# Normalised trunk layer: projections, short convolutions, chunked state-space scan, output norm

A Trainium2 kernel in Tile, and a series of changes to it. Each change is traced through the code, then its result is given.

The kernel normalises `x`, transposes it with TensorE, and splits each operand of the input, `a`, `s` and output projections into an F32R high part and a low remainder, so that three matmuls stand for one product. The input projection runs as 44 pairs of output tiles, each formed from seven Strassen-style block products; weights are fetched five items ahead and split about three items ahead through the tags `raw`, `whi` and `wlo`. Finished pairs are gated or convolved by steps which, from the fourth pair on, are filed in `later`, while the chunked state-space scan is threaded between the same items as the list `micro`. Results pass through DRAM tiles to the `a` and `s` products, the output projection and the last layer norm. Data and slot waits are generated from the recorded tile accesses, and `pin` adds scheduling edges that keep each engine in code order for the projection items from `START` on.

## The inputs

The reference program's inputs, by name, type and shape:

~~~text
x: float32 [1, 1024, 1024]
ln_in_g: float32 [1024]
ln_in_b: float32 [1024]
w_in: float32 [1, 1024, 11296]
conv_a_w: float32 [1, 3, 1024]
w_a_out: float32 [1, 1024, 1024]
conv_s_w: float32 [1, 4, 3072]
conv_s_b: float32 [1, 3072]
dt_bias: float32 [1, 32]
a_log: float32 [1, 32]
d_skip: float32 [1, 32]
norm_s_g: float32 [1, 2048]
w_s_out: float32 [1, 2048, 1024]
w_o: float32 [1, 1024, 1024]
ln_g: float32 [1, 1024]
ln_b: float32 [1, 1024]
~~~

## The kernel

This version passes the check below.

~~~python
from contextlib import ExitStack
import concourse.bass as bass
import concourse.tile as tile
from concourse import mybir
from concourse._compat import with_exitstack
F32 = mybir.dt.float32
F32R = mybir.dt.float32r
AF = mybir.ActivationFunctionType
ALU = mybir.AluOpType
PSUM = bass.MemoryType.PSUM
P = 128
L = 1024
D = 1024
KT = D // P
HALF = 512
NCH = 8
H = 32
G = 4
HD = 64
HG = 4
ALPHA = 2.0 ** 0.25
EPS = 1e-5
T_U, T_B, T_C, T_ZA, T_ZS, T_X, T_BM, T_CM, T_GA, T_GS = 0, 8, 16, 24, 32, 48, 64, 68, 72, 80
C_CW, C_CB, C_CA, C_LG, C_LB, C_NG, C_D = 0, 96, 120, 144, 152, 160, 176
@with_exitstack
def trunk_kernel(ctx: ExitStack, tc: tile.TileContext, x, w_in, w_dt, w_a, w_s, w_o, par, con,
                 dt_bias, a_log, ln_in_g, ln_in_b, ln_g, ln_b, out):
    nc = tc.nc
    V, S, Gp, PE, SP = nc.vector, nc.scalar, nc.gpsimd, nc.tensor, nc.sync
    def dram(name, n):
        return [tc.dram_tile([P, L], F32, name=f"{name}{j}") for j in range(n)]
    yag_d, sgs_d, sga_d, ya_d, res_d = (dram(n, KT) for n in ("yag_d", "sgs_d", "sga_d", "ya_d", "res_d"))
    xg_d, gat_d, zs_d = ([tc.dram_tile([P, 4, L], F32, name=f"{n}{g}") for g in range(G)] for n in ("xg_d", "gat_d", "zs_d"))
    bc_d = [tc.dram_tile([P, 2, L], F32, name=f"bc_d{g}") for g in range(G)]
    cum_d = tc.dram_tile([H, L], F32, name="cum_d")
    ecum_d = tc.dram_tile([H, L], F32, name="ecum_d")
    ssq_d = [tc.dram_tile([1, L], F32, name=f"ssq_d{g}") for g in range(G)]
    rst_d = [tc.dram_tile([1, L], F32, name=f"rst_d{g}") for g in range(G)]
    cst = ctx.enter_context(tc.tile_pool(name="cst", bufs=1))
    con_t = cst.tile([P, 512], F32, name="con_t")
    ident, upper, slow, ones = (con_t[:, i * P:(i + 1) * P] for i in range(4))
    par_t = cst.tile([P, 192], F32, name="par_t")
    def pc(col):
        return par_t[:, col:col + 1]
    eps_t = cst.tile([P, 1], F32, name="eps_t")
    V.memset(eps_t, EPS)
    mv_t = cst.tile([P, NCH, 2], F32, name="mv_t")
    rs_t = cst.tile([P, NCH], F32, name="rs_t")
    nb_t = cst.tile([P, NCH], F32, name="nb_t")
    dt_t = cst.tile([P, H, NCH], F32, name="dt_t")
    cum_t = cst.tile([P, H, NCH], F32, name="cum_t")
    dte_t = cst.tile([P, H, NCH], F32, name="dte_t")
    cdec_t = cst.tile([P, H, NCH], F32, name="cdec_t")
    def rsqrt(pool, r, v, n, tag):
        ve = pool.tile([P, n], F32, tag=tag + "a", name=tag + "a")
        q = pool.tile([P, n], F32, tag=tag + "b", name=tag + "b")
        S.activation(q, v, AF.Sqrt, bias=eps_t, scale=1.0)
        V.tensor_scalar(ve, v, EPS, -0.5, ALU.add, ALU.mult)
        V.reciprocal(r, q)
        if n == 1:
            V.scalar_tensor_tensor(q, r, ve, r, ALU.mult, ALU.mult)
        else:
            V.tensor_tensor(q, r, r, ALU.mult)
            V.tensor_tensor(q, q, ve, ALU.mult)
        V.scalar_tensor_tensor(r, q, 1.5, r, ALU.add, ALU.mult)
    def finish_stats(pool, st, mv, rs, nb, tag):
        V.bn_aggr(mv, st)
        rsqrt(pool, rs, mv[:, 1:2], 1, tag)
        V.scalar_tensor_tensor(nb, mv[:, 0:1], -1.0, rs, ALU.mult, ALU.mult)
    def sub_split(lo, full, hi, eng):
        return eng.tensor_tensor(lo, full, hi.bitcast(F32), ALU.subtract)
    def flat(t):
        return t.rearrange("p k f -> p (k f)")
    seen, behind = [None], {}
    def pin(keep):
        traced, new = nc.cur_bb.bb.instructions, []
        for ins in reversed(traced):
            if ins is seen[0]:
                break
            new.append(ins)
        seen[0] = traced[-1]
        for ins in reversed(new if keep else []):
            if ins.engine in behind:
                tc.add_manual_dep(ins, behind[ins.engine].name,
                                  mybir.DependencyInfo(mybir.DependencyClass.NoSync, mybir.DependencyReason.DATA),
                                  reason="pin")
            behind[ins.engine] = ins
    hp = tc.alloc_tile_pool(name="hp", bufs=1, side="right", reuse_waits="tile")
    ap = ctx.enter_context(tc.tile_pool(name="A", bufs=1, reuse_waits="tile"))
    pa = ctx.enter_context(tc.tile_pool(name="PA", bufs=1, space=PSUM, reuse_waits="tile"))
    est = tc.alloc_tile_pool(name="E", bufs=1, reuse_waits="tile")
    def unit(i, name):
        return hp.tile([P, 2, HALF], F32R, tag=f"q{i}", name=name)
    def full_unit(i, name):
        return hp.tile([P, L], F32, tag=f"q{i}", name=name)
    def otile(name):
        return ap.tile([P, L], F32, tag="O", name=name, bufs=4)
    def cv(name):
        return ap.tile([P, L], F32, tag="cv", name=name, bufs=2)
    def rawt(name):
        return ap.tile([P, HALF], F32, tag="raw", name=name, bufs=8)
    def bank(tag, name):
        return pa.tile([P, HALF], F32, tag=tag, name=name, bufs={"U": 2, "yy": 2}.get(tag, 1))
    B = {}
    PLACE = {"t2": 0, "t1": 1, "t3": 2, "t4": 3}
    def b_unit(n, k):
        i = 4 * k + PLACE[n] if n in PLACE else 16 + 4 * ("b11", "b21", "b22").index(n) + k
        B[n, k] = unit(i, f"{n}_{k}")
        return B[n, k]
    POST = [16 + k for k in range(4)] + [20 + k for k in range(4)]
    POST += [4 * k + PLACE[n] for n in ("t2", "t1", "t3", "t4") for k in range(4)] + [24 + k for k in range(4)]
    n_post = [0]
    def post_unit(name):
        n_post[0] += 1
        return unit(POST[(n_post[0] - 1) % 28], name)
    PROD = {1: ("a11", "b11"), 2: ("a12", "b21"), 3: ("s4", "b22"), 4: ("a22", "t4"),
            5: ("s1", "t1"), 6: ("s2", "t2"), 7: ("s3", "t3")}
    def xp(i):
        return ("cv", T_X + 2 * i, T_X + 2 * i + 1)
    def zp(i):
        return ("zs", T_ZS + 2 * i, T_ZS + 2 * i + 1)
    conv_pairs = [(("uc", T_U + i, T_C + i), ("bz", T_B + i, T_ZA + i)) for i in range(KT)]
    gates = [("ga", T_GA + 2 * i, T_GA + 2 * i + 1) for i in range(4)]
    gates += [("gs", T_GS + 2 * i, T_GS + 2 * i + 1) for i in range(4)]
    EARLY = 3
    pairs = [zp(0), zp(1), ("cv", T_BM, T_CM), xp(0), gates[0], xp(1)]
    group_at = {0: len(pairs) - 1}
    for g in range(1, G):
        pairs += [("cv", T_BM + g, T_CM + g), *conv_pairs[2 * g - 2], xp(2 * g), zp(2 * g), *conv_pairs[2 * g - 1],
                  xp(2 * g + 1), zp(2 * g + 1)]
        group_at[g] = len(pairs) - 1
    pairs += [gates[1], *conv_pairs[6], gates[2], gates[3], *conv_pairs[7], gates[4], gates[5], gates[6], gates[7]]
    NP = len(pairs)
    assert NP == 44
    items = [("p", p, j) for p in range(EARLY) for j in (1, 2)]
    items += [("p", p, j) for j in (3, 6, 5, 7, 4) for p in range(EARLY)]
    late = None
    for p in range(EARLY, NP):
        items += [("p", p, 1)] + ([late] if late else []) + [("p", p, j) for j in (2, 6, 5, 7, 4)]
        late = ("p", p, 3)
    items.append(late)
    items += [("a", j, kh) for j in range(KT) for kh in range(2)]
    items += [("s", g, j) for g in range(G) for j in range(KT)]
    LA, LF = 3, 5
    raws, s1s, ops = {}, {}, {}
    def fetch(n):
        if n >= len(items) or items[n][:2] in raws or items[n] in raws:
            return
        kind, i, j = items[n]
        if kind == "p":
            blocks = {}
            for w in ("a11", "a12", "a21", "a22"):
                k0 = (int(w[2]) - 1) * HALF
                r = est.tile([P, HALF], F32, name=f"e{i}_{w}") if i < 2 else rawt(f"raw{i}_{w}")
                SP.dma_start(r, w_in[pairs[i][int(w[1])], :, k0:k0 + HALF])
                blocks[w] = r
            raws[kind, i] = blocks
        else:
            r = rawt(f"raw_{kind}{i}_{j}")
            SP.dma_start(r, w_a[i, :, j * HALF:(j + 1) * HALF] if kind == "a" else
                         w_s[4 * i + j // 2, :, j % 2 * HALF:(j % 2 + 1) * HALF])
            raws[items[n]] = r
    def combine(p):
        if p in s1s:
            return
        r = raws["p", p]
        s1, s2 = (est.tile([P, HALF], F32, name=f"e{n}_{p}") if p < 2 and n == "s1" else
                  r["a11"] if p < 2 else ap.tile([P, HALF], F32, tag=n, name=f"{n}_{p}") for n in ("s1", "s2"))
        Gp.tensor_tensor(s1, r["a21"], r["a22"], ALU.add)
        if p < 2:
            Gp.tensor_tensor(r["a21"], r["a11"], r["a21"], ALU.subtract)
            Gp.tensor_tensor(s2, s1, r["a11"], ALU.subtract)
        else:
            Gp.tensor_tensor(s2, s1, r["a11"], ALU.subtract)
            Gp.tensor_tensor(r["a21"], r["a11"], r["a21"], ALU.subtract)
        s1s[p] = {"s1": s1, "s3": r["a21"], "s2": s2}
    def combine_last(p):
        if "s4" in s1s[p]:
            return
        a12 = raws["p", p]["a12"]
        Gp.tensor_tensor(a12, a12, s1s[p]["s2"], ALU.subtract)
        s1s[p]["s4"] = a12
    def source(n):
        kind, i, j = items[n]
        if kind != "p":
            return raws[items[n]]
        which = PROD[j][0]
        if which[0] == "s":
            combine(i)
            if which == "s4":
                combine_last(i)
            return s1s[i][which]
        return raws["p", i][which]
    his = {}
    def prep_hi(n, eng=None):
        if n >= len(items) or n in his:
            return
        fetch(n)
        src = source(n)
        kind, i, j = items[n]
        hi = his[n] = ap.tile([P, 4, P], F32R, tag="whi", name=f"whi{kind}{i}_{j}", bufs=LA + 1)
        if eng is None:
            S.activation(flat(hi), src, AF.Copy)
        else:
            eng.tensor_copy(flat(hi), src)
    def prep_lo(n):
        if n >= len(items) or n in ops:
            return None
        kind, i, j = items[n]
        lo = ap.tile([P, 4, P], F32R, tag="wlo", name=f"wlo{kind}{i}_{j}", bufs=LA)
        ops[n] = his[n], lo
        return sub_split(flat(lo), source(n), flat(his[n]), V)
    def prep(n, eng=None):
        prep_hi(n, eng)
        return prep_lo(n)
    xs = []
    for s in range(NCH):
        xt = full_unit(s, f"x{s}")
        SP.dma_start(xt, x[s * P:(s + 1) * P, :])
        xs.append(xt)
        if s == 3:
            SP.dma_start(con_t, con)
            SP.dma_start(par_t, par)
            wdt_raw = rawt("wdt_raw")[:, :KT * H].rearrange("p (k h) -> p k h", k=KT)
            SP.dma_start(wdt_raw, w_dt)
            fetch(0)
    db_t, al_t = (cdec_t.rearrange("p h c -> p (h c)")[:, i * H:(i + 1) * H] for i in range(2))
    SP.dma_start(db_t, dt_bias.partition_broadcast(P))
    SP.dma_start(al_t, a_log.partition_broadcast(P))
    wdt = est.tile([P, KT, 2 * H], F32R, name="wdt")
    warm = rawt("warm")
    dT = [rawt("dT0"), rawt("dT1")]
    V.memset(warm, 0.0)
    wps = bank("c4", "warm")
    for i in range(7):
        PE.matmul(wps, lhsT=warm[:, :P], rhs=warm, start=True, stop=True)
    last = {}
    def q(eng, f):
        if eng in last:
            with tc.issue_after(last[eng].ins):
                ins = f()
        else:
            ins = f()
        last[eng] = ins
        return ins
    lst = {}
    def stats(s, i):
        if i == 0:
            lst[s] = cst.tile([P, 2, 6], F32, tag="lst", name=f"lst{s}", bufs=2)
        q(V, lambda: V.bn_stats(lst[s][:, i, :], xs[s][:, i * HALF:(i + 1) * HALF]))
        if i == 1:
            q(V, lambda: V.bn_aggr(mv_t[:, s, :], lst[s]))
    def factors(s, between=lambda: None):
        ss = slice(s, s + 2)
        ve, r0 = (cst.tile([P, 2], F32, tag=f"ln{i}", name=f"ln{i}_{s}") for i in range(2))
        r = rs_t[:, ss]
        q(S, lambda: S.activation(r0, mv_t[:, ss, 1], AF.Sqrt, bias=eps_t, scale=1.0))
        q(V, lambda: V.tensor_scalar(ve, mv_t[:, ss, 1], EPS, -0.5, ALU.add, ALU.mult))
        between()
        q(V, lambda: V.reciprocal(r, r0))
        q(V, lambda: V.tensor_tensor(r0, r, r, ALU.mult))
        q(V, lambda: V.tensor_tensor(r0, r0, ve, ALU.mult))
        q(V, lambda: V.scalar_tensor_tensor(r, r0, 1.5, r, ALU.add, ALU.mult))
        q(V, lambda: V.scalar_tensor_tensor(nb_t[:, ss], mv_t[:, ss, 0], -1.0, r, ALU.mult, ALU.mult))
    def norm(s, eng):
        xt, r, nb = xs[s], rs_t[:, s:s + 1], nb_t[:, s:s + 1]
        if eng is V:
            q(V, lambda: V.tensor_scalar(xt, xt, r, nb, ALU.mult, ALU.add))
        else:
            q(S, lambda: S.activation(xt, xt, AF.Identity, bias=nb, scale=r))
    hf = [{}, {}]
    def evac(hf_i, k, ps):
        if k % 4 not in hf[hf_i]:
            hf[hf_i][k % 4] = full_unit(8 + 2 * (k % 4) + hf_i, f"hf{hf_i}{k % 4}")
        full = hf[hf_i][k % 4][:, k // 4 * HALF:(k // 4 + 1) * HALF]
        q(S, lambda: S.activation(full, ps, AF.Identity, bias=pc(C_LB + k), scale=pc(C_LG + k)))
        name = {(0, 0): "b11", (0, 1): "b21", (1, 1): "b22"}.get((hf_i, k // 4))
        if name:
            u = b_unit(name, k % 4)
            q(V, lambda: V.tensor_copy(u[:, 0, :], full))
            q(V, lambda: sub_split(u[:, 1, :], full, u[:, 0, :], V))
    for s in (0, 1):
        stats(s, 0)
        stats(s, 1)
    trs = [bank(t, f"tr0{i}") for i, t in enumerate(("U", "cx", "yy", "yy", "U", "c4", "tr", "st"))]
    factors(0, lambda: stats(2, 0))
    norm(0, S)
    norm(1, S)
    stats(2, 1)
    stats(3, 0)
    stats(3, 1)
    factors(2)
    norm(3, V)
    norm(2, S)
    Gp.tensor_copy(wdt[:, :, 0:H], wdt_raw)
    Gp.tensor_tensor(wdt[:, :, H:], wdt_raw, wdt[:, :, 0:H].bitcast(F32), ALU.subtract)
    with tc.issue_after(last[V].ins):
        last[V] = prep(0, V)
    for s in (0, 1, 3, 2):
        for k in range(KT):
            PE.transpose(trs[k][:, s % 4 * P:(s % 4 + 1) * P], xs[s][:, k * P:(k + 1) * P], ident)
    for k in range(KT):
        evac(0, k, trs[k])
        if k in (4, 6):
            stats(4, k // 2 - 2)
    stats(5, 0)
    stats(5, 1)
    factors(4, lambda: stats(6, 0))
    norm(4, S)
    norm(5, S)
    stats(6, 1)
    stats(7, 0)
    stats(7, 1)
    factors(6)
    norm(7, V)
    norm(6, S)
    def second_half():
        order = (0, 4, 1, 5, 2, 6, 3, 7)
        trs = {k: bank(("c4", "tr", "st")[i % 3], f"tr1{k}") for i, k in enumerate(order)}
        for k in order:
            for s in (4, 5, 7, 6):
                PE.transpose(trs[k][:, s % 4 * P:(s % 4 + 1) * P], xs[s][:, k * P:(k + 1) * P], ident)
            evac(1, k, trs[k])
    def quarter_sums():
        for k in range(4):
            b11, b21 = hf[0][k][:, :HALF], hf[0][k][:, HALF:]
            b12, b22 = hf[1][k][:, :HALF], hf[1][k][:, HALF:]
            tt = cv(f"t12_{k}"), cv(f"t34_{k}")
            t = {"t1": tt[0][:, :HALF], "t2": tt[0][:, HALF:], "t3": tt[1][:, :HALF], "t4": tt[1][:, HALF:]}
            V.tensor_tensor(t["t1"], b12, b11, ALU.subtract)
            V.tensor_tensor(t["t2"], b22, t["t1"], ALU.subtract)
            V.tensor_tensor(t["t3"], b22, b12, ALU.subtract)
            V.tensor_tensor(t["t4"], b21, t["t2"], ALU.subtract)
            for n in ("t2", "t1", "t3", "t4"):
                u = b_unit(n, k)
                S.activation(u[:, 0, :], t[n], AF.Copy)
                sub_split(u[:, 1, :], t[n], u[:, 0, :], V)
    def dt_project(hf_i):
        dps = bank("c4", f"dps{hf_i}")
        steps = [(k, "b11") for k in range(4)] + ([(k, "t1") for k in range(4)] if hf_i else [])
        steps += [(k, "b22" if hf_i else "b21") for k in range(4, KT)]
        for i, (k, n) in enumerate(steps):
            u = B[n, k % 4]
            PE.matmul(dps[:2 * H, :], lhsT=wdt[:, k, :], rhs=u[:, 0, :], start=(i == 0), stop=False)
            PE.matmul(dps[:2 * H, :], lhsT=wdt[:, k, :], rhs=u[:, 1, :], start=False, stop=(i == len(steps) - 1))
        S.activation(dT[hf_i][:2 * H, :], dps[:2 * H, :], AF.Copy)
    w4 = []
    def dt_turn():
        trd = bank("tr", "trd")
        trd3 = trd.rearrange("p (c h) -> p c h", c=NCH)
        for c in range(NCH):
            PE.transpose(trd3[:, c, :], dT[c // 4][:2 * H, c % 4 * P:(c % 4 + 1) * P], ident[:2 * H, :2 * H])
        w4.append(cv("w4").rearrange("p (i h c) -> p i h c", i=4, h=H))
        v = w4[0][:, 0]
        S.activation(v, trd3[:, :, 0:H].rearrange("p c h -> p h c"), AF.Copy)
        V.tensor_tensor(v, v, trd3[:, :, H:].rearrange("p c h -> p h c"), ALU.add)
        V.tensor_tensor(v, v, db_t.unsqueeze(2).to_broadcast([P, H, NCH]), ALU.add)
    def dt_values():
        v, e, s1, s2 = (w4[0][:, i] for i in range(4))
        S.activation(e, v, AF.Abs)
        ex = S.activation(e, e, AF.Exp, bias=0.0, scale=-1.0)
        V.tensor_scalar(s1, e, 2.0, None, ALU.add)
        V.reciprocal(s2, s1)
        V.tensor_tensor(s1, e, s2, ALU.mult)
        V.tensor_tensor(s2, s1, s1, ALU.mult)
        V.tensor_scalar(e, s2, 2.0 / 17.0, 2.0 / 15.0, ALU.mult, ALU.add)
        for d in (13, 11, 9, 7, 5, 3, 1):
            V.tensor_tensor(e, e, s2, ALU.mult)
            V.tensor_scalar(e, e, 2.0 / d, None, ALU.add)
        V.tensor_tensor(e, e, s1, ALU.mult)
        V.tensor_scalar(v, v, 0.0, None, ALU.max)
        V.tensor_tensor(dt_t, v, e, ALU.add)
        with tc.issue_after(ex.ins):
            S.activation(al_t, al_t, AF.Exp)
        V.scalar_tensor_tensor(s1, dt_t, -1.0, al_t.unsqueeze(2).to_broadcast([P, H, NCH]), ALU.mult, ALU.mult)
        s1f = s1.rearrange("p h c -> p (h c)")
        pc1 = bank("tr", "pc1")
        PE.matmul(pc1[:, 0:256], lhsT=upper, rhs=s1f, start=True, stop=True)
        PE.matmul(pc1[:, 256:512], lhsT=slow, rhs=s1f, start=True, stop=True)
        cumf = cum_t.rearrange("p h c -> p (h c)")
        V.tensor_copy(cumf, pc1[:, 0:256])
        S.activation(dte_t.rearrange("p h c -> p (h c)"), pc1[:, 256:512], AF.Exp)
        pc2 = bank("st", "pc2")
        PE.matmul(pc2[:, 0:256], lhsT=ones, rhs=s1f, start=True, stop=True)
        S.activation(cdec_t.rearrange("p h c -> p (h c)"), pc2[:, 0:256], AF.Exp)
        for i in range(2):
            PE.transpose(pc2[:, 256 + i * P:256 + (i + 1) * P], cumf[:, i * P:(i + 1) * P], ident)
        ce = cv("ceT")
        cT, eT = (ce[:, i * 256:(i + 1) * 256].rearrange("p (i l) -> p i l", i=2) for i in range(2))
        V.tensor_copy(cT.rearrange("p i l -> p (i l)"), pc2[:, 256:512])
        S.activation(eT.rearrange("p i l -> p (i l)"), pc2[:, 256:512], AF.Exp)
        for i in range(2):
            rows = slice(i * 16, (i + 1) * 16)
            SP.dma_start(cum_d[rows, :].rearrange("h (c l) -> (h c) l", c=NCH), cT[:, i, :])
            SP.dma_start(ecum_d[rows, :].rearrange("h (c l) -> (h c) l", c=NCH), eT[:, i, :])
    kept, taken = {}, set()
    def take(p, o1, o2):
        kind, ta, tb = pairs[p]
        if kind == "uc":
            i = ta - T_U
            def scale():
                kept[i] = cv(f"acc{i}")
                S.activation(kept[i], o1, AF.Copy, scale=pc(C_CA + 3 * i + 2))
            def conv():
                acc = kept[i]
                for d in (1, 2):
                    V.scalar_tensor_tensor(acc[:, d:], o1[:, :L - d], pc(C_CA + 3 * i + 2 - d), acc[:, d:], ALU.mult, ALU.add)
            steps = [lambda: V.tensor_tensor(o1, o2, o1, ALU.mult), scale, conv]
        elif kind == "bz":
            i = ta - T_B
            def first():
                V.tensor_tensor(o1, o1, kept.pop(i), ALU.mult)
                S.activation(o2, o2, AF.Silu)
            steps = [first, lambda: V.tensor_tensor(o2, o2, o1, ALU.mult), lambda: SP.dma_start(ya_d[i], o2)]
        elif kind == "cv":
            o = {}
            def conv(t, r):
                j = t - T_X
                o[t] = cv(f"cv{t}")
                S.activation(o[t], r, AF.Identity, bias=pc(C_CB + j), scale=pc(C_CW + 4 * j + 3))
                for d in (1, 2, 3):
                    V.scalar_tensor_tensor(o[t][:, d:], r[:, :L - d], pc(C_CW + 4 * j + 3 - d), o[t][:, d:], ALU.mult, ALU.add)
            def close(t):
                j = t - T_X
                S.activation(o[t], o[t], AF.Silu)
                S.dma_start(xg_d[j // 4][:, j % 4, :] if j < 16 else bc_d[(j - 16) % 4][:, (j - 16) // 4, :], o[t])
            steps = [lambda: conv(ta, o1), lambda: conv(tb, o2), lambda: close(ta), lambda: close(tb)]
        else:
            def gate(t, r):
                S.activation(r, r, AF.Silu if kind == "zs" else AF.Sigmoid)
                S.dma_start({"zs": lambda: zs_d[(t - T_ZS) // 4][:, (t - T_ZS) % 4, :], "ga": lambda: sga_d[t - T_GA],
                             "gs": lambda: sgs_d[t - T_GS]}[kind](), r)
            steps = [lambda: gate(ta, o1), lambda: gate(tb, o2)]
        steps[-1] = (lambda f: lambda: (f(), taken.add(p)))(steps[-1])
        if p < EARLY:
            for f in steps:
                f()
        else:
            for d, f in enumerate(steps):
                later.setdefault(now[0] + d, []).append(f)
    later, now = {}, [0]
    sd = {}
    XT, ZS, BC, EM, YT, XD, XW, CB, BS, ST = ({} for _ in range(10))
    def srows(g, c):
        return slice(c * P, (c + 1) * P)
    def s_load(n):
        g, c = divmod(n, NCH)
        cs = srows(g, c)
        for i in range(2):
            EM[n, i] = sd["p"].tile([P, HG, P], F32, tag="em", name=f"em{n}_{i}", bufs=4)
            h0 = 8 * g + 4 * i
            SP.dma_start(EM[n, i], cum_d[h0:h0 + HG, cs].partition_broadcast(P))
        BC[n] = sd["p"].tile([P, 2, P], F32, tag="bc", name=f"bc{n}", bufs=2)
        SP.dma_start(BC[n], bc_d[g][:, :, cs])
    def s_load_x(n):
        g, c = divmod(n, NCH)
        XT[n] = sd["p"].tile([P, 4, P], F32, tag="x", name=f"xT{n}", bufs=2)
        SP.dma_start(XT[n], xg_d[g][:, :, srows(g, c)])
    def s_load_y(n):
        g, c = divmod(n, NCH)
        YT[n] = sd["p"].tile([P, 4, P], F32, tag="y", name=f"y{n}", bufs=2)
        if c > 0:
            for i in range(2):
                src = ecum_d[8 * g:8 * g + 8, srows(g, c)].rearrange("(t i) l -> i t l", i=2)[i]
                SP.dma_start(YT[n][i * HD:(i + 1) * HD], src.partition_broadcast(HD))
    def s_load_z(n):
        g, c = divmod(n, NCH)
        ZS[n] = sd["p"].tile([P, 4, P], F32, tag="z", name=f"z{n}", bufs=1)
        SP.dma_start(ZS[n], zs_d[g][:, :, srows(g, c)])
    def s_decay(n, i):
        g, c = divmod(n, NCH)
        em = EM[n, i]
        for h in range(HG):
            S.activation(em[:, h, :], em[:, h, :], AF.Relu, bias=cum_t[:, 8 * g + 4 * i + h, c:c + 1], scale=-1.0)
        for j in range(2 if i else 0):
            S.activation(EM[n, j], EM[n, j], AF.Exp, bias=0.0, scale=-1.0)
    def s_turn(n, i):
        g, c = divmod(n, NCH)
        ps = bank("tr", f"tr{n}_{i}")
        for t in range(2):
            PE.transpose(ps[:, t * P:(t + 1) * P], XT[n][:, 2 * i + t, :], ident)
        hs = slice(8 * g + 4 * i, 8 * g + 4 * i + HG)
        if i == 0:
            if c < NCH - 1:
                PE.transpose(ps[:, 256:384], BC[n][:, 0, :], ident)
                BS[n] = sd["p"].tile([P, P], F32, tag="bs", name=f"bs{n}", bufs=2)
                S.activation(BS[n], ps[:, 256:384], AF.Copy)
            PE.matmul(ps[:, 384:512], lhsT=BC[n][:, 0, :], rhs=BC[n][:, 1, :], start=True, stop=True)
            CB[n] = sd["p"].tile([P, P], F32, tag="cb", name=f"cb{n}", bufs=1)
            V.tensor_tensor(CB[n], ps[:, 384:512], upper, ALU.mult)
        xd = sd["p"].tile([P, HG, HD], F32, tag="xd", name=f"xd{n}_{i}", bufs=2)
        V.tensor_tensor(xd, ps[:, 0:256].rearrange("p (h d) -> p h d", h=HG),
                        dt_t[:, hs, c].unsqueeze(2).to_broadcast([P, HG, HD]), ALU.mult)
        XD[n, i] = xd
    def s_mask(n):
        for i in range(2):
            V.tensor_tensor(EM[n, i], EM[n, i], CB[n].unsqueeze(1).to_broadcast([P, HG, P]), ALU.mult)
    def s_weigh(n):
        g, c = divmod(n, NCH)
        for i in range(2 if c < NCH - 1 else 0):
            hs = slice(8 * g + 4 * i, 8 * g + 4 * i + HG)
            xw = XW[n, i] = sd["p"].tile([P, HG, HD], F32, tag="xw", name=f"xw{n}_{i}", bufs=2)
            Gp.tensor_tensor(xw, XD[n, i], dte_t[:, hs, c].unsqueeze(2).to_broadcast([P, HG, HD]), ALU.mult)
    YA, YB, NS_ = {}, {}, {}
    def s_main(n):
        g, c = divmod(n, NCH)
        YA[n] = bank("yy", f"ya{n}")
        if c > 0:
            YB[n] = bank("yy", f"yb{n}")
            for t in range(4):
                PE.matmul(YB[n][:, t * P:(t + 1) * P], lhsT=ST[g][:, t * P:(t + 1) * P], rhs=BC[n][:, 1, :],
                          start=True, stop=True)
        for i in range(2):
            for h in range(HG):
                t, o = 2 * i + h // 2, (h % 2) * HD
                PE.matmul(YA[n][o:o + HD, t * P:(t + 1) * P], lhsT=XD[n, i][:, h, :], rhs=EM[n, i][:, h, :],
                          start=True, stop=True)
        if c < NCH - 1:
            st = bank("st", f"st{n}")
            for i in range(2):
                PE.matmul(st[:, i * 256:(i + 1) * 256], lhsT=BS[n], rhs=XW[n, i].rearrange("p h d -> p (h d)"),
                          start=True, stop=True)
            if c == 0:
                ST[g] = sd["p"].tile([P, HALF], F32, tag="S", name=f"S{g}", bufs=1)
                S.activation(ST[g], st, AF.Copy)
            else:
                s3 = ST[g].rearrange("p (h d) -> p h d", h=8)
                Gp.tensor_tensor(s3, s3, cdec_t[:, 8 * g:8 * g + 8, c].unsqueeze(2).to_broadcast([P, 8, HD]), ALU.mult)
                NS_[n] = st
    def s_state(n):
        if n in NS_:
            g = n // NCH
            V.tensor_tensor(ST[g], NS_[n], ST[g], ALU.add)
    def s_rows(n):
        g, c = divmod(n, NCH)
        y = YT[n].rearrange("p t l -> p (t l)")
        if c > 0:
            V.tensor_tensor(y, YB[n], y, ALU.mult)
            V.tensor_tensor(y, YA[n], y, ALU.add)
        else:
            S.activation(y, YA[n], AF.Copy)
    def s_gate(n):
        g, c = divmod(n, NCH)
        y = YT[n]
        for t in range(4):
            V.scalar_tensor_tensor(y[:, t, :], XT[n][:, t, :], pc(C_D + 4 * g + t), y[:, t, :], ALU.mult, ALU.add)
        V.tensor_tensor(y, y, ZS[n], ALU.mult)
    def s_square(n):
        S.activation(ZS[n], YT[n], AF.Square)
    def s_fold(n):
        z = ZS[n]
        Gp.tensor_tensor(z[:, 0:2, :], z[:, 0:2, :], z[:, 2:4, :], ALU.add)
        Gp.tensor_tensor(z[:, 0, :], z[:, 0, :], z[:, 1, :], ALU.add)
    def s_store(n):
        g, c = divmod(n, NCH)
        SP.dma_start(gat_d[g][:, :, srows(g, c)], YT[n])
    def s_sum(n):
        g, c = divmod(n, NCH)
        ps = bank("tr", f"trs{n}")
        PE.matmul(ps[0:1, 256:384], lhsT=ones[:, 0:1], rhs=ZS[n][:, 0, :], start=True, stop=True)
        row = sd["p"].tile([1, P], F32, tag="row", name=f"row{n}", bufs=1)
        S.activation(row, ps[0:1, 256:384], AF.Copy, scale=1.0 / 512.0)
        S.dma_start(ssq_d[g][:, srows(g, c)], row)
        if c == NCH - 1:
            group_rstd(g)
    def group_rstd(g):
        ms = cst.tile([P, NCH], F32, tag="ms", name=f"ms{g}")
        Gp.dma_start(ms, ssq_d[g].squeeze(0).rearrange("(p c) -> p c", c=NCH))
        r = cst.tile([P, NCH], F32, tag="rr", name=f"rr{g}")
        rsqrt(cst, r, ms, NCH, "rq")
        Gp.dma_start(rst_d[g].squeeze(0).rearrange("(p c) -> p c", c=NCH), r)
    NS = G * NCH
    micro = []
    def stage(*fs):
        fs = [f for f in fs if f[1] < NS]
        if fs:
            micro.append((max(f[1] for f in fs) // NCH, fs))
    stage((s_load, 0), (s_load_x, 0))
    stage((s_load, 1), (s_load_x, 1), (s_load_y, 0), (s_load_z, 0))
    stage((s_decay, 0, 0))
    stage((s_decay, 0, 1))
    stage((s_turn, 0, 0))
    stage((s_turn, 0, 1))
    stage((s_mask, 0), (s_weigh, 0))
    for n in range(NS):
        stage((s_main, n), (s_decay, n + 1, 0))
        stage((s_rows, n), (s_decay, n + 1, 1), (s_load, n + 2))
        stage((s_gate, n), (s_state, n))
        stage((s_turn, n + 1, 0), (s_square, n), (s_load_y, n + 1))
        stage((s_turn, n + 1, 1), (s_fold, n), (s_store, n), (s_load_x, n + 2))
        stage((s_mask, n + 1), (s_weigh, n + 1))
        stage((s_sum, n), (s_load_z, n + 1))
    def start_post():
        sd["p"].release()
        xp_ = sd["x"] = tc.alloc_tile_pool(name="X", bufs=1, reuse_waits="tile")
        for k in range(KT):
            r = xtile(k % 7, f"ya{k}")
            SP.dma_start(r, ya_d[k])
            ya_raw[k] = r
    def xtile(i, name, dt=F32, shape=(P, L)):
        return sd["x"].tile(list(shape), dt, tag=f"x{i}", name=name)
    ya_raw, Y, acc, sga, M, WO = {}, {}, {}, {}, {}, {}
    def halves(s, k, src):
        for hf_i in range(2):
            u = Y[s, k, hf_i] = post_unit(f"{s}_{k}{hf_i}")
            part = src[:, hf_i * HALF:(hf_i + 1) * HALF]
            S.activation(u[:, 0, :], part, AF.Copy)
            sub_split(u[:, 1, :], part, u[:, 0, :], V)
    def prep_y(g, k):
        rb = otile(f"rb{g}_{k}")
        Gp.dma_start(rb, rst_d[g].squeeze(0).partition_broadcast(P))
        y = otile(f"gt{4 * g + k}")
        Gp.dma_start(y, gat_d[g][:, k, :])
        V.scalar_tensor_tensor(y, y, pc(C_NG + 4 * g + k), rb, ALU.mult, ALU.mult)
        halves(f"y{g}", k, y)
    n_bank = [0]
    def pbank(name):
        n_bank[0] += 1
        return bank(("U", "cx", "yy", "tr", "U", "c4", "yy", "st")[n_bank[0] % 8], name)
    def mm3(ps, hi, lo, k, u, start, stop):
        PE.matmul(ps, lhsT=hi[:, k, :], rhs=u[:, 0, :], start=start, stop=False)
        PE.matmul(ps, lhsT=hi[:, k, :], rhs=u[:, 1, :], start=False, stop=False)
        PE.matmul(ps, lhsT=lo[:, k, :], rhs=u[:, 0, :], start=False, stop=stop)
    hcols = (slice(0, HALF), slice(HALF, L))
    abank = {}
    def item_a(j, kh, hi, lo):
        if kh == 0:
            sga[j] = otile(f"sga{j}")
            SP.dma_start(sga[j], sga_d[j])
        for hf_i in range(2):
            if kh == 0:
                abank[hf_i] = pbank(f"p_wa{j}_{hf_i}")
            for k in range(4):
                mm3(abank[hf_i], hi, lo, k, Y["a", 4 * kh + k, hf_i], kh == 0 and k == 0, kh == 1 and k == 3)
        if kh == 1:
            for hf_i in range(2):
                V.tensor_tensor(sga[j][:, hcols[hf_i]], abank[hf_i], sga[j][:, hcols[hf_i]], ALU.mult)
            SP.dma_start(yag_d[j], sga[j])
            if 1 <= j < 5:
                prep_y(0, j - 1)
    gy = {}
    def load_gy(j):
        for n, src in (("sg", sgs_d), ("yg", yag_d)):
            gy[n, j] = otile(f"{n}{j}")
            SP.dma_start(gy[n, j], src[j])
    def split_wo(k, hf_i, u):
        r = rawt(f"raw_wo{k}_{hf_i}")
        SP.dma_start(r, w_o[k, :, hcols[hf_i]])
        WO[k, hf_i] = u
        S.activation(u[:, 0, :], r, AF.Copy)
        sub_split(u[:, 1, :], r, u[:, 0, :], V)
    norm_t = {}
    def residual(s):
        if s == 0:
            for i, (n, src) in enumerate((("ag", ln_in_g), ("ab", ln_in_b))):
                t = norm_t[n] = full_unit(POST[20 + i], n)
                SP.dma_start(t, src.partition_broadcast(P))
                S.activation(t, t, AF.Copy, scale=ALPHA)
        r = full_unit(POST[22 + s % 2], f"rs{s}")
        SP.dma_start(r, x[s * P:(s + 1) * P, :])
        S.activation(r, r, AF.Identity, bias=nb_t[:, s:s + 1], scale=rs_t[:, s:s + 1])
        Gp.tensor_tensor(r, r, norm_t["ag"], ALU.mult)
        Gp.tensor_tensor(r, r, norm_t["ab"], ALU.add)
        Gp.dma_start(res_d[s], r)
    def item_s(g, j, hi, lo):
        if g == 0:
            acc[j] = xtile(j, f"acc{j}") if j < 7 else cv("acc7")
        ps = [pbank(f"p_ws{g}_{j}_{i}") for i in range(2)]
        for hf_i in range(2):
            for k in range(4):
                mm3(ps[hf_i], hi, lo, k, Y[f"y{g}", k, hf_i], k == 0, k == 3)
        if g < 3 and 1 <= j < 5:
            prep_y(g + 1, j - 1)
        if g == 1:
            residual(j)
        if g == 3 and j < KT - 1:
            load_gy(j + 1)
        for hf_i in range(2):
            sl = hcols[hf_i]
            part = acc[j][:, sl]
            if g == 0:
                S.activation(part, ps[hf_i], AF.Copy)
                continue
            V.tensor_tensor(part, ps[hf_i], part, ALU.add)
            if g == 3:
                V.tensor_tensor(part, part, gy["sg", j][:, sl], ALU.mult)
                V.tensor_tensor(part, part, gy["yg", j][:, sl], ALU.add)
                u = M[j, hf_i] = post_unit(f"m{j}_{hf_i}")
                S.activation(u[:, 0, :], part, AF.Copy)
                sub_split(u[:, 1, :], part, u[:, 0, :], V)
        if g == 2 and j == KT - 1:
            load_gy(0)
        if g == 3:
            if j < 4:
                split_wo(j, 0, unit(POST[8 + j], f"wo{j}_0"))
            if 1 <= j < 5:
                split_wo(3 + j, 0, xtile(j - 1, f"wo{3 + j}_0", F32R, (P, 2, HALF)))
            if j == 5:
                for n, i, src in (("lg", 4, ln_g), ("lb", 5, ln_b)):
                    norm_t[n] = xtile(i, n)
                    SP.dma_start(norm_t[n], src.partition_broadcast(P))
    U, C4, O = {}, {}, {}
    EBANK = {(0, 1): "U", (1, 1): "yy", (2, 1): "yy", (0, 2): "cx", (1, 2): "U", (2, 2): "cx",
             (0, 3): "c4", (1, 3): "tr", (2, 3): "st", (0, 5): "cx", (1, 5): "tr", (2, 5): "st",
             (0, 4): "cx", (1, 4): "tr", (2, 4): "st"}
    def item_p(p, j, hi, lo):
        early = p < EARLY
        if j == 1:
            U[p] = bank(EBANK[p, 1] if early else "U", f"pU{p}")
            O[p] = otile(f"oa{p}") if p != 2 else est.tile([P, L], F32, name="oa2"), \
                otile(f"ob{p}") if p != 2 else est.tile([P, L], F32, name="ob2")
        if j in (1, 6, 7):
            ps = U[p]
        elif early:
            ps = bank(EBANK[p, j], f"p{j}_{p}")
        elif j in (5, 3):
            if j == 5:
                C4[p] = bank("c4", f"p4_{p}")
            ps = C4[p]
        else:
            ps = bank("cx", f"p{j}_{p}")
        bn = PROD[j][1]
        for k in range(4):
            first = k == 0 and (early and j in (1, 2, 3, 4, 5) or j in (1, 2, 5, 4))
            u = B[bn, k]
            PE.matmul(ps, lhsT=hi[:, k, :], rhs=u[:, 0, :], start=first, stop=False, skip_group_check=True)
            PE.matmul(ps, lhsT=hi[:, k, :], rhs=u[:, 1, :], start=False, stop=False, skip_group_check=True)
            PE.matmul(ps, lhsT=lo[:, k, :], rhs=u[:, 0, :], start=False, stop=(k == 3), skip_group_check=True)
        oa, ob = O[p]
        oal, oah, obl, obh = oa[:, :HALF], oa[:, HALF:], ob[:, :HALF], ob[:, HALF:]
        if j == 1:
            S.activation(oal, ps, AF.Copy)
        elif j == 2:
            V.tensor_tensor(oal, ps, oal, ALU.add)
        elif j == 4:
            V.tensor_tensor(obl, ps, obl, ALU.add)
            if early:
                take(p, *O.pop(p))
        elif early:
            if j == 3:
                S.activation(oah, ps, AF.Copy)
            elif j == 6:
                V.tensor_tensor(oah, ps, oah, ALU.add)
            elif j == 5:
                V.tensor_tensor(oah, ps, oah, ALU.add)
                S.activation(obh, ps, AF.Copy)
            else:
                V.tensor_tensor(obh, ps, obh, ALU.add)
                S.activation(obl, ps, AF.Copy)
        elif j == 6:
            S.activation(oah, ps, AF.Copy)
        elif j == 7:
            S.activation(obl, ps, AF.Copy)
            V.tensor_tensor(obh, C4[p], obl, ALU.add)
        elif j == 3:
            V.tensor_tensor(oah, ps, oah, ALU.add)
            take(p, *O.pop(p))
    first_of = {}
    for n, it in enumerate(items):
        if it[0] == "p" and it[2] == 1:
            first_of[n] = it[1]
    START = 7 * EARLY
    for n, (kind, i, j) in enumerate(items):
        now[0] = n
        for k in range(n, n + LF + 1):
            fetch(k)
        if n >= START and n + 2 in first_of:
            combine(first_of[n + 2])
        if n >= START and n - 2 in first_of:
            combine_last(first_of[n - 2])
        if n < START or kind != "p":
            for k in range(n, n + LA + 1):
                prep_hi(k)
                if k < n + LA:
                    prep_lo(k)
        else:
            prep_hi(n + LA)
            prep_lo(n + LA - 1)
        hi, lo = ops.pop(n)
        ops[n] = None
        if kind == "p":
            item_p(i, j, hi, lo)
            if n == 2 * EARLY - 1:
                dt_project(0)
                second_half()
            if n == 3 * EARLY - 1:
                quarter_sums()
            if n == 4 * EARLY + 1:
                dt_project(1)
                dt_turn()
            if n == START - 2:
                dt_values()
            if n == START - 1:
                est.release()
                sd["p"] = tc.alloc_tile_pool(name="S", bufs=1, reuse_waits="tile")
        elif kind == "a":
            item_a(i, j, hi, lo)
        else:
            item_s(i, j, hi, lo)
        for f in later.pop(n, ()):
            f()
        if kind == "p" and n >= START:
            if micro:
                if group_at[micro[0][0]] in taken:
                    for f, *a in micro.pop(0)[1]:
                        f(*a)
                if not micro:
                    start_post()
            if i == NP - 1 and j in (2, 6, 5, 7):
                assert not micro
                for k in range(2):
                    kk = 2 * (2, 6, 5, 7).index(j) + k
                    halves("a", kk, ya_raw[kk])
        pin(kind == "p" and n >= START)
    for k in range(KT):
        split_wo(k, 1, unit(POST[12 + k], f"wo{k}_1"))
    lg, lb = norm_t["lg"], norm_t["lb"]
    res, st = {}, {}
    def load_res(s):
        res[s] = otile(f"res{s}")
        SP.dma_start(res[s], res_d[s])
    def project(s, i, lo, n):
        sl = slice(lo, lo + n)
        ps = pbank(f"p_wo{s}_{i}")[:, :n]
        for k in range(KT):
            mh, ml = (M[k, s // 4][:, v, s % 4 * P:(s % 4 + 1) * P] for v in range(2))
            w = WO[k, lo // HALF]
            cols = slice(lo % HALF, lo % HALF + n)
            PE.matmul(ps, lhsT=mh, rhs=w[:, 0, cols], start=(k == 0), stop=False)
            PE.matmul(ps, lhsT=mh, rhs=w[:, 1, cols], start=False, stop=False)
            PE.matmul(ps, lhsT=ml, rhs=w[:, 0, cols], start=False, stop=(k == KT - 1))
        V.tensor_tensor(res[s][:, sl], ps, res[s][:, sl], ALU.add)
        V.bn_stats(st[s][:, i, :], res[s][:, sl])
    def norm_out(s, n):
        last_row = s == NCH - 1
        r = res[s]
        mv = cst.tile([P, 2], F32, tag="mv", name=f"mv{s}", bufs=2)
        rs, nb = (cst.tile([P, 1], F32, tag="w" + n_, name=f"{n_}{s}", bufs=2) for n_ in ("rs", "nb"))
        finish_stats(cst, st[s][:, :n, :], mv, rs, nb, "lo")
        cut = 832 if last_row else 0
        if last_row:
            V.scalar_tensor_tensor(r[:, :cut], r[:, :cut], mv[:, 0:1], lg[:, :cut], ALU.subtract, ALU.mult)
            V.scalar_tensor_tensor(r[:, :cut], r[:, :cut], rs, lb[:, :cut], ALU.mult, ALU.add)
            S.dma_start(out[s * P:(s + 1) * P, :cut], r[:, :cut])
        sl = slice(cut, D)
        S.activation(r[:, sl], r[:, sl], AF.Identity, bias=nb, scale=rs)
        Gp.tensor_tensor(r[:, sl], r[:, sl], lg[:, sl], ALU.mult)
        Gp.tensor_tensor(r[:, sl], r[:, sl], lb[:, sl], ALU.add)
        SP.dma_start(out[s * P:(s + 1) * P, sl], r[:, sl])
    for s in range(3):
        load_res(s)
    for s in range(NCH):
        if s != 1:
            st[s] = cst.tile([P, 3, 6], F32, tag="st", name=f"st{s}", bufs=2)
        if s == 0:
            st[1] = cst.tile([P, 3, 6], F32, tag="st", name="st1", bufs=2)
            for i in range(2):
                for t in range(2):
                    project(t, i, i * HALF, HALF)
        elif s == NCH - 1:
            for i, (lo, n) in enumerate(((0, 512), (512, 256), (768, 256))):
                project(s, i, lo, n)
        elif s > 1:
            for i in range(2):
                project(s, i, i * HALF, HALF)
        if s + 3 < NCH:
            load_res(s + 3)
        norm_out(s, 3 if s == NCH - 1 else 2)
    sd["x"].release()
    hp.release()
def _layout(inputs):
    import numpy as np
    a = {k: np.asarray(v) for k, v in inputs.items()}
    w = a["w_in"][0]
    main = np.concatenate([w[:, :9216], w[:, 9248:]], axis=1)
    def tiles(m):
        k, n = m.shape
        return m.reshape(k // P, P, n // P, P).transpose(2, 1, 0, 3).reshape(n // P, P, k)
    def cols(m):
        return m.reshape(-1, P).T
    csw, caw = a["conv_s_w"][0], a["conv_a_w"][0]
    par = np.concatenate([
        csw.reshape(4, 24, P).transpose(2, 1, 0).reshape(P, 96),
        cols(a["conv_s_b"][0]),
        caw.reshape(3, KT, P).transpose(2, 1, 0).reshape(P, 24),
        cols(a["ln_in_g"]), cols(a["ln_in_b"]), cols(a["norm_s_g"][0]),
        cols(np.repeat(a["d_skip"][0], HD)),
    ], axis=1)
    up = np.triu(np.ones((P, P), np.float32))
    con = np.concatenate([np.eye(P, dtype=np.float32), up, np.tril(np.ones((P, P), np.float32), -1),
                          np.ones((P, P), np.float32)], axis=1)
    return {
        "x": a["x"][0],
        "w_in": tiles(main),
        "w_dt": w[:, 9216:9248].reshape(KT, P, H).transpose(1, 0, 2),
        "w_a": tiles(a["w_a_out"][0]),
        "w_s": a["w_s_out"][0].reshape(G, 4, P, 4, 2, P).transpose(0, 3, 2, 4, 1, 5).reshape(16, P, D),
        "w_o": a["w_o"][0].reshape(KT, P, D),
        "par": par, "con": con,
        "dt_bias": a["dt_bias"][0], "a_log": a["a_log"][0],
        "ln_in_g": a["ln_in_g"], "ln_in_b": a["ln_in_b"],
        "ln_g": a["ln_g"][0], "ln_b": a["ln_b"][0],
    }
def kernel(**inputs):
    import numpy as _np
    import concourse.bacc as _bacc
    import concourse.tile as _tile
    from concourse import mybir as _mybir
    from concourse.bass_utils import run_bass_kernel_spmd as _run
    nc = _bacc.Bacc("TRN2", target_bir_lowering=False, num_devices=1)
    arrays, args = {}, []
    for name, a in _layout(inputs).items():
        a = _np.ascontiguousarray(a)
        arrays[f"in_{name}_dram"] = a
        args.append(nc.dram_tensor(f"in_{name}_dram", a.shape, _mybir.dt.from_np(a.dtype), kind="ExternalInput").ap())
    args.append(nc.dram_tensor("out_0_dram", (L, D), F32, kind="ExternalOutput").ap())
    with _tile.TileContext(nc) as tc:
        trunk_kernel(tc, *args)
    r = _run(nc, [arrays], core_ids=[0])
    return r.results[0]["out_0_dram"].reshape(1, L, D)
~~~

## The check

Each version is built for the chip and then run in the instruction-level simulator with its race detector on. The run must end, and the outputs must be finite and agree with the reference within bounds. A version can fail by a data race (a PSUM bank conflict among them), a semaphore race, a deadlock, NaN or inf, wrong values, a read of memory that it has not written, or a refusal by the build. The simulator fills memory that was never written with NaN and refuses most reads of bytes that still belong to an earlier tile. Tile gives a tile its slot at its first write; tiles of one tag take their slots in the order in which the code first writes them, while other ready work may be reordered; a deadlock over slots is found when the kernel is built.

## Change 1, to the kernel above

~~~diff
--- before.py
+++ after.py
@@ -207,7 +207,7 @@
         if n >= len(items) or n in ops:
             return None
         kind, i, j = items[n]
-        lo = ap.tile([P, 4, P], F32R, tag="wlo", name=f"wlo{kind}{i}_{j}", bufs=LA)
+        lo = ap.tile([P, 4, P], F32R, tag="wlo", name=f"wlo{kind}{i}_{j}", bufs=LA + 1)
         ops[n] = his[n], lo
         return sub_split(flat(lo), source(n), flat(his[n]), V)
     def prep(n, eng=None):
~~~

The change gives the `wlo` tag in pool `A` one more buffer, `LA + 1` in place of `LA`, the same count as `whi`. Two things are to be checked: whether `cst`, `hp`, `A` and `E` together still fit in a partition of SBUF while `est` is live, and whether each `lo` tile keeps its slot until the last matmul of its item has read it.

`hp` has 28 tags, `q0` to `q27`, of 4 KiB each: 112 KiB. Pool `A` has four `O` and two `cv` tiles of 4 KiB, eight `raw` of 2 KiB, `s1` and `s2` of 2 KiB, four `whi` of 2 KiB and now four `wlo` of 2 KiB: 16 + 8 + 16 + 4 + 8 + 8 = 60 KiB. In `cst`, `con_t` is 2 KiB, `par_t` 0.75 KiB, and `dt_t`, `cum_t`, `dte_t` and `cdec_t` 1 KiB each: 6.75 KiB before its small tiles.

`est` has eight `e{i}_{w}` blocks and the two `s1` blocks of pairs 0 and 1 at 2 KiB, `wdt` at 2 KiB, and `oa2` and `ob2` at 4 KiB: 30 KiB. The Trainium skill's SBUF page gives about 208 KiB usable per partition. 208 - 112 - 60 - 6.75 is 29.25 KiB, less than the 30 KiB that pool `E` needs while the other three pools are live.

A `lo` slot is released only after all accessors of its tile, matmuls included, so that place holds. The build stops at the allocation of `E`.

Verdict: the build refuses it.

Result: the version was refused by the build.

~~~text
ValueError: Not enough space for pool "E" with 30 kb per partition, max_allocated=0 in MemoryType.SB. There was 28.1875 kb per partition left
  Pool allocated at kernel.py:91
  line 918, in kernel: trunk_kernel(tc, *args)
~~~

## Change 2, to the kernel above

~~~diff
--- before.py
+++ after.py
@@ -26,7 +26,17 @@
 def trunk_kernel(ctx: ExitStack, tc: tile.TileContext, x, w_in, w_dt, w_a, w_s, w_o, par, con,
                  dt_bias, a_log, ln_in_g, ln_in_b, ln_g, ln_b, out):
     nc = tc.nc
-    V, S, Gp, PE, SP = nc.vector, nc.scalar, nc.gpsimd, nc.tensor, nc.sync
+    pinned = [False]
+    class Queue:
+        def __init__(self, engine):
+            self.engine = engine
+        def __getattr__(self, name):
+            f = getattr(self.engine, name)
+            def issue(*a, **k):
+                ins = f(*a, **k)
+                return tc.keep_in_program_order(ins) if pinned[0] else ins
+            return issue
+    V, S, Gp, PE, SP = (Queue(e) for e in (nc.vector, nc.scalar, nc.gpsimd, nc.tensor, nc.sync))
     def dram(name, n):
         return [tc.dram_tile([P, L], F32, name=f"{name}{j}") for j in range(n)]
     yag_d, sgs_d, sga_d, ya_d, res_d = (dram(n, KT) for n in ("yag_d", "sgs_d", "sga_d", "ya_d", "res_d"))
@@ -71,20 +81,6 @@
         return eng.tensor_tensor(lo, full, hi.bitcast(F32), ALU.subtract)
     def flat(t):
         return t.rearrange("p k f -> p (k f)")
-    seen, behind = [None], {}
-    def pin(keep):
-        traced, new = nc.cur_bb.bb.instructions, []
-        for ins in reversed(traced):
-            if ins is seen[0]:
-                break
-            new.append(ins)
-        seen[0] = traced[-1]
-        for ins in reversed(new if keep else []):
-            if ins.engine in behind:
-                tc.add_manual_dep(ins, behind[ins.engine].name,
-                                  mybir.DependencyInfo(mybir.DependencyClass.NoSync, mybir.DependencyReason.DATA),
-                                  reason="pin")
-            behind[ins.engine] = ins
     hp = tc.alloc_tile_pool(name="hp", bufs=1, side="right", reuse_waits="tile")
     ap = ctx.enter_context(tc.tile_pool(name="A", bufs=1, reuse_waits="tile"))
     pa = ctx.enter_context(tc.tile_pool(name="PA", bufs=1, space=PSUM, reuse_waits="tile"))
@@ -762,6 +758,7 @@
     START = 7 * EARLY
     for n, (kind, i, j) in enumerate(items):
         now[0] = n
+        pinned[0] = kind == "p" and n >= START
         for k in range(n, n + LF + 1):
             fetch(k)
         if n >= START and n + 2 in first_of:
@@ -811,7 +808,6 @@
                 for k in range(2):
                     kk = 2 * (2, 6, 5, 7).index(j) + k
                     halves("a", kk, ya_raw[kk])
-        pin(kind == "p" and n >= START)
     for k in range(KT):
         split_wo(k, 1, unit(POST[12 + k], f"wo{k}_1"))
     lg, lb = norm_t["lg"], norm_t["lb"]
~~~

The change removes `pin` and wraps each engine in a `Queue` that passes every instruction issued while `pinned[0]` is set to `tc.keep_in_program_order`. Two things are to be checked: whether the order kept over the pinned items lets every tile's first write get its slot, and whether the `Queue` objects and their return values serve `q`, `last`, `norm` and `prep` as the engines did.

`pinned[0]` is true for items 21 to 307. At item `n`, `prep_hi(n + LA)` takes one of four `whi` slots and `prep_lo(n + LA - 1)` one of three `wlo` slots; item `n - 1` held both, and its matmuls stand earlier in the code. `raw` holds two pairs; from `p = 4` on, pair `p + 1` is fetched two items after `(p, 1)`, and the last `lo` of pair `p - 1` is made one item before `(p, 1)`. These waits point backwards, so code order can meet them, and `pin` already held each engine to that order over the same items in the kernel above. One load waits forwards: `ya7` shares tag `x0` with `ya0`, which `halves` reads at item `(43, 2)`. The next SP transfer is the fetch one item later, so nothing ahead of that `halves` needs it.

Each engine has one `Queue` object, so `last` can be keyed by it and `eng is V` in `norm` compares the same object. `prep(0, V)` reaches `tensor_copy` through `__getattr__`. `q` runs up to item 5 and `ex.ins` is read at item 19, both with `pinned[0]` false, so `issue` returns the engine's own instruction.

Verdict: it passes the check.

Result: the version passed the check.

## Change 3, to the kernel above

~~~diff
--- before.py
+++ after.py
@@ -414,17 +414,20 @@
             steps = [first, lambda: V.tensor_tensor(o2, o2, o1, ALU.mult), lambda: SP.dma_start(ya_d[i], o2)]
         elif kind == "cv":
             o = {}
-            def conv(t, r):
+            def bias(t, r):
                 j = t - T_X
                 o[t] = cv(f"cv{t}")
                 S.activation(o[t], r, AF.Identity, bias=pc(C_CB + j), scale=pc(C_CW + 4 * j + 3))
-                for d in (1, 2, 3):
-                    V.scalar_tensor_tensor(o[t][:, d:], r[:, :L - d], pc(C_CW + 4 * j + 3 - d), o[t][:, d:], ALU.mult, ALU.add)
+            def tap(t, r, d):
+                c = C_CW + 4 * (t - T_X) + 3 - d
+                V.scalar_tensor_tensor(o[t][:, d:], r[:, :L - d], pc(c), o[t][:, d:], ALU.mult, ALU.add)
             def close(t):
                 j = t - T_X
                 S.activation(o[t], o[t], AF.Silu)
                 S.dma_start(xg_d[j // 4][:, j % 4, :] if j < 16 else bc_d[(j - 16) % 4][:, (j - 16) // 4, :], o[t])
-            steps = [lambda: conv(ta, o1), lambda: conv(tb, o2), lambda: close(ta), lambda: close(tb)]
+            steps = [lambda: bias(ta, o1), lambda: (tap(ta, o1, 1), bias(tb, o2)), lambda: tap(ta, o1, 2),
+                     lambda: tap(ta, o1, 3), lambda: (tap(tb, o2, 1), close(ta)), lambda: tap(tb, o2, 2),
+                     lambda: tap(tb, o2, 3), lambda: close(tb)]
         else:
             def gate(t, r):
                 S.activation(r, r, AF.Silu if kind == "zs" else AF.Sigmoid)
~~~

The change splits each `conv` of a `cv` pair into `bias` and three `tap` calls, spreading its work over eight items instead of four. Two things are to be checked: whether `o1` and `o2` are last read before later `oa` and `ob` tiles need their `O` slots, and whether each `close` is issued before the write that needs its `cv` slot.

Let `take` file a `cv` pair `p` at item T, one item after `(p + 1, 1)`. `tap(ta, o1, 3)` is step 3, at T+3, and `tap(tb, o2, 3)` is step 6, at T+6. Tag `O` has four slots. The `oa` of pair `p + 2` is first written at its `j == 1`, item T+6, and its `ob` at `j == 7`, item T+11. `o1` has been free since T+3 and `o2` since T+6, so both slots come back in time.

`bias` first writes the two `cv` tiles at T and T+1; `close(ta)` is at T+4 and `close(tb)` at T+7. The next pair is taken at T+7, and its step 0 is appended to `later` behind `close(tb)`. A `cv` pair then writes at T+7 into the slot of `ta` and at T+8 into that of `tb`; a `uc` pair writes `acc` at T+8. Each write follows the close that frees its slot.

The taps keep the order 1, 2, 3 and the same columns. Pair 5 enters `taken` at item 49; group 1 waits for pair 14 at item 106, after the last `close` of pair 13 at item 105, so `micro` still empties at item 299, before the assertion at 302.

Verdict: it passes the check.

Result: the version passed the check.

## Change 4, to the kernel above

~~~diff
--- before.py
+++ after.py
@@ -26,7 +26,17 @@
 def trunk_kernel(ctx: ExitStack, tc: tile.TileContext, x, w_in, w_dt, w_a, w_s, w_o, par, con,
                  dt_bias, a_log, ln_in_g, ln_in_b, ln_g, ln_b, out):
     nc = tc.nc
-    V, S, Gp, PE, SP = nc.vector, nc.scalar, nc.gpsimd, nc.tensor, nc.sync
+    pinned = [False]
+    class Queue:
+        def __init__(self, engine):
+            self.engine = engine
+        def __getattr__(self, name):
+            f = getattr(self.engine, name)
+            def issue(*a, **k):
+                ins = f(*a, **k)
+                return tc.keep_in_program_order(ins) if pinned[0] else ins
+            return issue
+    V, S, Gp, PE, SP = (Queue(e) for e in (nc.vector, nc.scalar, nc.gpsimd, nc.tensor, nc.sync))
     def dram(name, n):
         return [tc.dram_tile([P, L], F32, name=f"{name}{j}") for j in range(n)]
     yag_d, sgs_d, sga_d, ya_d, res_d = (dram(n, KT) for n in ("yag_d", "sgs_d", "sga_d", "ya_d", "res_d"))
@@ -811,7 +821,6 @@
                 for k in range(2):
                     kk = 2 * (2, 6, 5, 7).index(j) + k
                     halves("a", kk, ya_raw[kk])
-        pin(kind == "p" and n >= START)
     for k in range(KT):
         split_wo(k, 1, unit(POST[12 + k], f"wo{k}_1"))
     lg, lb = norm_t["lg"], norm_t["lb"]
~~~

The change wraps the engines in `Queue`, which calls `tc.keep_in_program_order` while `pinned[0]` is set, and drops the call to `pin` but keeps its definition. Two things are to be checked: whether `pinned[0]` takes the values that the items from `START` on need, and whether the program order then in force lets every tile's first write get its slot.

`pinned = [False]` is the only assignment, so `issue` returns the bare `ins` at every item and `pin` stays uncalled. The edges that `pin` drew were of class `mybir.DependencyClass.NoSync`: they fix scheduling order and carry no data. Waits for data and for slots come from the recorded tile accesses, so the items from `START` on need no other value.

The scheduler is then free to move ready work, while tiles of one tag are still first written in code order. At item `n`, `prep_hi(n + LA)` takes the `whi` slot of item `n - 1` and `prep_lo(n + LA - 1)` its `wlo` slot, both last read by matmuls earlier in the code. Four `em` slots hold two chunks: `s_load` of chunk `n + 2` follows `s_main` of chunk `n`. `s_load_z` of chunk `n + 1` follows `s_sum` of chunk `n` in the same stage, so one `z` slot is enough. The load `ya7` waits for `halves` to read `ya0`, and that read needs the `ya0` load and the matmuls of item `(43, 1)`, which free its unit, but no SP transfer behind `ya7`. Over these items the last readers of a `raw`, `O` or `cv` slot likewise stand earlier in the code than the write that takes it. Waits therefore form no circle.

Verdict: it passes the check.

Result: the version passed the check.

## Change 5, to the kernel above

~~~diff
--- before.py
+++ after.py
@@ -770,9 +770,7 @@
             combine_last(first_of[n - 2])
         if n < START or kind != "p":
             for k in range(n, n + LA + 1):
-                prep_hi(k)
-                if k < n + LA:
-                    prep_lo(k)
+                prep(k)
         else:
             prep_hi(n + LA)
             prep_lo(n + LA - 1)
~~~

Outside the pinned items, the change calls `prep(k)` for every `k` up to `n + LA`, so that `prep_lo` runs as far ahead as `prep_hi`. Two things are to be checked: whether the `lo` of item `n + LA` can wait for one of three `wlo` slots without blocking the matmuls that free it, and whether `source(k)` holds the same block for both `hi` and `lo`.

At an unpinned item `n`, `prep(n + LA)` comes before `item_p`, `item_a` or `item_s`. `wlo` has three slots, held by items `n`, `n + 1` and `n + 2`, so the `sub_split` for item `n + 3` waits on VectorE for the matmuls of item `n`. Those read the `hi` and `lo` of item `n` and `B` or `Y` units, and write a PSUM bank; every VectorE write or bank read that they need stands in the code before this `sub_split`. Nothing they need is behind it, so they finish and free the slot. At the border, item 20 makes the `lo` of item 23, and at item 21 `prep_lo` finds it in `ops` and returns.

`combine` and `combine_last` return early once done, so the two `source(k)` calls inside one `prep(k)` give the same block. The overwrites come later than the reads: for pair 0, `a11` and `a12` are split as items 0 and 1 by `n = 0`, while `combine(0)` and `combine_last(0)`, called for item 6, first run at `n = 3`.

Verdict: it passes the check.

Result: the version passed the check.

## Change 6, to the kernel above

~~~diff
--- before.py
+++ after.py
@@ -436,8 +436,8 @@
             for f in steps:
                 f()
         else:
-            for d, f in enumerate(steps):
-                later.setdefault(now[0] + d, []).append(f)
+            for i, f in enumerate(steps):
+                later.setdefault(now[0] + i, []).append(f)
     later, now = {}, [0]
     sd = {}
     XT, ZS, BC, EM, YT, XD, XW, CB, BS, ST = ({} for _ in range(10))
~~~

The change renames the index of the loop in `take` that files deferred steps into `later` from `d` to `i`. Two things are to be checked: whether each step is still filed under the item `now[0]` plus its position, and whether the `i` that `scale`, `conv`, `first` and the `ya_d[i]` store read is the pair's block index when they run.

`later.setdefault(now[0] + i, []).append(f)` runs with `i` counting up from 0, so every step is filed under the same item as its position asks. The filing holds.

In `take`, `i = ta - T_U` and `i = ta - T_B` set the block index in a local variable, and `scale`, `conv`, `first` and `lambda: SP.dma_start(ya_d[i], o2)` close over that variable. The loop now rebinds the same variable. All `uc` and `bz` pairs have `p` at or above `EARLY`, and their steps run from `later.pop(n, ())` after `take` has returned. Both kinds have three steps, so each closure then reads `i` as 2.

`kept[2]` is written and popped consistently, but all eight `bz` pairs store to `ya_d[2]`, and `ya_d[0]` is never written. `start_post` loads each `ya_d[k]`, beginning with `ya_d[0]`: 128 x 1024 unwritten elements, which are NaN in the simulator. The coefficients `pc(C_CA + 3 * i + 2)` are wrong too, but they give finite numbers that stop nothing before this load.

Verdict: it produces NaN or inf.

Result: the version produced NaN or inf.

~~~text
NonfiniteError: ya_d0_81 has 131072 nan elements, 100%
~~~
